# A change to a kernel

A Trainium2 kernel in raw Bass. Each change is traced through the code before it is run; then its result is given, and at the end why.

## The inputs

From the reference program:

~~~python
D_MODEL = 1024
BATCH = 1
SEQ = 512
DEPTH = 1
N_MIXERS = 3
RMS_EPS = 1e-6
RW_HEAD = 64
RW_HEADS = D_MODEL // RW_HEAD
RW_DECAY_LORA = 64
RW_AAA_LORA = 64
RW_GATE_LORA = 128
RW_LNX_EPS = 64e-5
RW_N_MIX = 6
SC_WIDTH = 3
LRU_WIDTH = D_MODEL
LRU_HEADS = 4
LRU_BLOCK = LRU_WIDTH // LRU_HEADS
LRU_CONV = 4
LRU_C = 8.0
N_EXPERTS = 16
EXPERT_FF = 2 * D_MODEL
CAPACITY_FACTOR = 2
N_LAYERS_A = (DEPTH + N_MIXERS - 1) // N_MIXERS
N_LAYERS_B = (DEPTH + N_MIXERS - 2) // N_MIXERS
N_LAYERS_C = DEPTH // N_MIXERS
kernel_name = "hybrid_rwkv7_shortconv_rglru_ecmoe_encoder"
~~~

The reference program's inputs, by name, type and shape:

~~~text
x: float32 [1, 512, 1024]
norm_mix_g: float32 [1, 1024]
norm_ffn_g: float32 [1, 1024]
router_w: float32 [1, 1024, 16]
exp_w_gate: float32 [1, 16, 1024, 2048]
exp_w_up: float32 [1, 16, 1024, 2048]
exp_w_down: float32 [1, 16, 2048, 1024]
final_norm_g: float32 [1024]
rw_mu: float32 [1, 6, 1024]
rw_w_in: float32 [1, 3, 1024, 1024]
rw_w0: float32 [1, 2, 1024]
rw_w1: float32 [1, 2, 1024, 64]
rw_w2: float32 [1, 2, 64, 1024]
rw_a0: float32 [1, 2, 1024]
rw_a1: float32 [1, 2, 1024, 64]
rw_a2: float32 [1, 2, 64, 1024]
rw_g1: float32 [1, 1024, 128]
rw_g2: float32 [1, 128, 1024]
rw_k_k: float32 [1, 1024]
rw_k_a: float32 [1, 1024]
rw_r_k: float32 [1, 16, 64]
rw_lnx_g: float32 [1, 1024]
rw_lnx_b: float32 [1, 1024]
rw_w_out: float32 [1, 1024, 1024]
sc_w_in: float32 [0, 1024, 3072]
sc_conv_w: float32 [0, 3, 1024]
sc_w_out: float32 [0, 1024, 1024]
lru_w_in: float32 [0, 1024, 2048]
lru_conv_w: float32 [0, 4, 1024]
lru_conv_b: float32 [0, 1024]
lru_w_a: float32 [0, 2, 4, 256, 256]
lru_b_a: float32 [0, 2, 1024]
lru_w_x: float32 [0, 2, 4, 256, 256]
lru_b_x: float32 [0, 2, 1024]
lru_lambda: float32 [0, 2, 1024]
lru_w_out: float32 [0, 1024, 1024]
~~~

## The kernel

This version passes the check below. Parts that the changes do not touch are left out, as marked.

~~~python
from contextlib import ExitStack
import numpy as np
import concourse.bass as bass
from concourse import mybir
F32 = mybir.dt.float32
ALU = mybir.AluOpType
ACT = mybir.ActivationFunctionType
AX_X = mybir.AxisListType.X
P = 128
D = 1024
SEQ = 512
TILES = SEQ // P
DC = D // P
HEAD = 64
HEADS = D // HEAD
HALF = 512
LORA = 64
EXPERTS = 16
CAP = 2 * SEQ // EXPERTS
FF = 2048
# ... lines 21 to 23 left out
BASE = 16
LEVELS = 2
GIVEN = 1
# ... lines 27 to 30 left out
C_ID, C_CUM, C_SCORE, C_LEVEL, C_EYE, C_TRI, C_ONES, C_HEAD, C_SEL, C_IOTA, C_END = np.cumsum(
# ... lines 32 to 56 left out
def wait_alone(eng, sem, value, tick):
    eng.wait_ge(sem, value)
    eng.sem_inc(tick, 1)
TILE_ORDER = (TILES - 1, *range(TILES - 1))
# ... lines 61 to 67 left out
def head_norm(dve, keep, t):
    chain, head_stat = keep["chain"], keep["head_stat"]
    y3 = keep["y"][:, TILE_ORDER[t], :].rearrange("p (h v) -> p h v", v=HEAD)
    def spread(i):
        return head_stat[:, i, :].unsqueeze(2).to_broadcast([P, HEADS, HEAD])
# ... lines 73 to 92 left out
def build_trunk(nc, io, out):
    scr = {
        name: nc.dram_tensor(f"scratch_{name}", shape, F32, kind="Internal").ap()
# ... lines 96 to 101 left out
    with ExitStack() as ctx:
        keep = {
            "con": ctx.enter_context(nc.sbuf_tensor("con", [P, C_END], F32)),
            "vec": ctx.enter_context(nc.sbuf_tensor("vec", [P, V_END, DC], F32)),
            "gate_low": ctx.enter_context(nc.sbuf_tensor("gate_low", [P, SEQ], F32)),
            "bonus": ctx.enter_context(nc.sbuf_tensor("bonus", [P, TILES, HEADS], F32)),
            "lent": ctx.enter_context(nc.sbuf_tensor("lent_slot", [P, DC, D], F32)),
            "w_out_load": ctx.enter_context(nc.semaphore("w_out_load")),
            "decays_in": ctx.enter_context(nc.semaphore("decays_in")),
            "sp_tick": ctx.enter_context(nc.semaphore("sp_tick")),
            "g2": ctx.enter_context(nc.sbuf_tensor("g2", [P, D], F32)),
            "g2_load": ctx.enter_context(nc.semaphore("g2_load")),
            "head_stat": ctx.enter_context(nc.sbuf_tensor("head_stat", [P, 4, HEADS], F32)),
            **{name: ctx.enter_context(nc.semaphore(name)) for name in ("centred", "squared", "spread_ready", "head_root", "bonus_step", "bonus_done", "lnx_load")},
            "chain": Chain(nc.vector, ctx.enter_context(nc.semaphore("dve_chain"))),
        }
        with nc.sbuf_tensor("y", [P, TILES, D], F32) as y:
# ... lines 119 to 121 left out
            with ExitStack() as moe:
                for name, shape in (("res", [P, TILES, D]), ("slot", [P, TILES, EXPERTS]), ("aff", [P, TILES, EXPERTS])):
                    keep[name] = moe.enter_context(nc.sbuf_tensor(name, shape, F32))
                ring = [moe.enter_context(nc.sbuf_tensor(f"ring{k}", [P, DC, D], F32)) for k in range(RING - 1)]
                keep["ring"] = [*ring[:2], keep["lent"], ring[2]]
                keep["landed"] = [[moe.enter_context(nc.semaphore(f"weights_landed{k}_{half}")) for half in range(2)] for k in range(RING)]
                mix_output(nc, io, scr, keep)
                experts(nc, io, keep, out)
def mix_inputs(nc, io, scr, keep):
    con, vec = keep["con"], keep["vec"]
    ident = con[:, C_ID:C_ID + P]
    with ExitStack() as ctx:
        def sb(name, *shape):
            return ctx.enter_context(nc.sbuf_tensor(name, list(shape), F32))
        def sem(name):
            return ctx.enter_context(nc.semaphore(name))
# ... lines 138 to 151 left out
        stat = sb("stat", P, 3, TILES)
        ps = [ctx.enter_context(nc.psum_tensor(f"mi_ps{i}", [P, HALF], F32)) for i in range(8)]
# ... lines 154 to 174 left out
        def bonus_products(pe, c):
# ... lines 176 to 178 left out
            for t in range(TILES):
                last = pe.matmul(ps[7][:, 4 * t:4 * t + 4], rk[:, P * t:P * t + P], con[:, C_SEL:C_SEL + 4], start=True, stop=True)
# ... lines 181 to 213 left out
        def _(pool):
# ... lines 215 to 230 left out
            for c in range(DC):
                pool.wait_ge(sw_done, c + 1)
                pool.dma_start(scr["sw"][c // TILES, c % TILES], tok[:, c % 2, :]).then_inc(sw_out[c % 2], 16)
                def spill(name, z, src):
                    dst = scr[name] if z is None else scr[name][z]
                    pool.dma_start(dst[:, :, c, :].rearrange("t p s -> p t s"),
                                   src.rearrange("p (t s) -> p t s", s=P)).then_inc(chunk_out, 16)
                if c == DC - 1:
                    pool.wait_ge(proj_mm, 2 * DC - 1)
                    pool.wait_ge(v_scaled, DC)
                    for k in range(DC):
                        pool.tensor_tensor(xm[1][:, k, :], scaled(k), hT[:, k, 1:SEQ + 1], ALU.add).then_inc(v_mixed, 1)
# ... lines 243 to 251 left out
        def _(act):
            for t in range(TILES):
                act.wait_ge(x_load[t], 16)
                act.activation(shift[:, 2 * t:2 * t + 2, :].rearrange("p a b -> p (a b)"), x_in[:, t, :], ACT.Square,
                               accum_out=stat[:, 0, t:t + 1]).then_inc(sq_done, 1)
                act.wait_ge(norm_max, t + 1)
                act.activation(stat[:, 1, t:t + 1], stat[:, 2, t:t + 1], ACT.Sqrt).then_inc(root_done, 1)
            act.wait_ge(low_zero, 1)
            for i, (dst, fn) in enumerate(((tw, ACT.Tanh), (xa, ACT.Copy))):
                act.wait_ge(low_mm, i + 1)
                for z in range(2):
                    rows = slice(LORA * z, LORA * z + LORA)
                    last = act.activation(dst[rows, z, :], ps[i % 2][rows, :], fn)
                last.then_inc(low_ev, 1)
            act.wait_ge(low_mm, 3)
            act.activation(keep["gate_low"][:, :], ps[0][:, :], ACT.Sigmoid).then_inc(low_ev, 1)
            for c in range(DC):
# ... lines 269 to 273 left out
                act.activation(kT[:, :], ps[2][:, :], ACT.Copy).then_inc(kr_ev, 1)
# ... lines 275 to 285 left out
                act.activation(rT[:, :], ps[3][:, :], ACT.Copy).then_inc(kr_ev, 1)
            for k in range(2):
                act.wait_ge(sw_out[k], 16 * TILES)
            for t in range(2):
                act.wait_ge(v_mm, t + 1)
                act.activation(tok[:, t, 0:HALF], ps[t][:, :], ACT.Copy).then_inc(v_ev, 1)
        @block.tensor
        def _(pe):
            pe.wait_ge(ident_load, 32)
            for t in range(TILES):
                pe.wait_ge(h_done, t + 1)
                for g in range(2):
                    for c in range(4):
                        last = pe.transpose(ps[2 * t + g][:, P * c:P * c + P], x_in[:, t, P * (4 * g + c):P * (4 * g + c + 1)], ident)
                    last.then_inc(turned, 1)
            pe.wait_ge(low_load, 16 * 5)
            pe.wait_ge(hT_done, 2 * TILES)
            for i in range(3):
                if i == 2:
                    pe.wait_ge(low_ev, 1)
                for c in range(DC):
                    pe.wait_ge(xm_done, DC * i + c + 1)
                    last = pe.matmul(ps[i % 2][:, :], low_w[:, i, c, :], xm[i % 2][:, c, :], start=c == 0, stop=c == DC - 1)
                last.then_inc(low_mm, 1)
            for c in range(DC):
# ... lines 311 to 321 left out
                for m in range(2):
# ... lines 323 to 325 left out
                    for k in range(DC):
                        if c == 0:
                            pe.wait_ge(xm_done, DC * (3 + m) + k + 1)
                        last = pe.matmul(ps[2 + m][:, :], w_ring[:, q % 2, m, k, P * (c % 2):P * (c % 2) + P],
                                         xm[(3 + m) % 2][:, k, :], start=k == 0, stop=k == DC - 1)
                    last.then_inc(proj_mm, 1)
# ... lines 332 to 345 left out
            for t in range(2):
                for k in range(DC):
                    pe.wait_ge(v_mixed, k + 1)
                    last = pe.matmul(ps[t][:, :], xm[1][:, k, P * t:P * t + P], w_v[:, k, :], start=k == 0, stop=k == DC - 1)
                last.then_inc(v_mm, 1)
            bonus_products(pe, DC - 1)
        @block.vector
        def _(dve):
# ... lines 354 to 356 left out
            for z in range(2):
                other = slice(LORA * (1 - z), LORA * (1 - z) + LORA)
                dve.memset(tw[other, z, :], 0.0)
                last = dve.memset(xa[other, z, :], 0.0)
            last.then_inc(low_zero, 1)
            for t in range(TILES):
                dve.wait_ge(sq_done, t + 1)
                dve.tensor_scalar(stat[:, 2, t:t + 1], stat[:, 0, t:t + 1], 1.0 / D, EPS, ALU.mult, ALU.add).then_inc(norm_max, 1)
                dve.wait_ge(root_done, t + 1)
                chain.link(dve.reciprocal(stat[:, 1, t:t + 1], stat[:, 1, t:t + 1]))
                dve.tensor_scalar(x_in[:, t, :], x_in[:, t, :], stat[:, 1, t:t + 1], None, ALU.mult).then_inc(h_done, 1)
            dve.wait_ge(ident_load, 32)
            for t in range(TILES):
                for g in range(2):
                    dve.wait_ge(turned, 2 * t + g + 1)
                    dve.tensor_tensor(hT[:, 4 * g:4 * g + 4, 1 + P * t:1 + P * t + P], ps[2 * t + g][:, :].rearrange("p (c s) -> p c s", s=P),
                                      vec[:, V_NORM, 4 * g:4 * g + 4].unsqueeze(2).to_broadcast([P, 4, P]), ALU.mult).then_inc(hT_done, 1)
            dve.wait_ge(hT_done, 2 * TILES)
            def mix(i, c):
                dve.scalar_tensor_tensor(out=xm[i % 2][:, c, :], in0=shift[:, c, :], scalar=vec[:, V_MU + MIXES[i], c:c + 1],
                                         in1=hT[:, c, 1:SEQ + 1], op0=ALU.mult, op1=ALU.add).then_inc(xm_done, 1)
# ... lines 378 to 388 left out
            for c in range(DC):
                for h in range(2):
# ... lines 391 to 393 left out
                    cols = slice(HALF * h, HALF * h + HALF)
                    dve.tensor_tensor(tok[:, c % 2, cols], ps[h][:, :], w0_row[:, c // TILES, cols], ALU.add).then_inc(sw_sum, 1)
# ... lines 396 to 401 left out
                dve.scalar_tensor_tensor(out=kk[:, :], in0=kT[:, :], scalar=vec[:, V_KK, c:c + 1], in1=rn[:, :],
                                         op0=ALU.mult, op1=ALU.mult).then_inc(kk_done, 1)
                dve.wait_ge(kk_done, c + 1)
                for z in range(2):
# ... lines 406 to 409 left out
                    last = dve.tensor_tensor(bz[:, z, :], kk[:, :], aT[:, z, :], ALU.mult)
                last.then_inc(keys_done, 1)
# ... lines 412 to 415 left out
                dve.scalar_tensor_tensor(out=rk[:, :], in0=rT[:, :], scalar=vec[:, V_RK, c:c + 1], in1=ts[:, :],
                                         op0=ALU.mult, op1=ALU.mult).then_inc(rk_done, 1)
# ... lines 418 to 420 left out
def recurrence(nc, io, scr, keep):
    con, y = keep["con"], keep["y"]
    ident = con[:, C_ID:C_ID + P]
    with ExitStack() as ctx:
        def sb(name, *shape):
            return ctx.enter_context(nc.sbuf_tensor(name, list(shape), F32))
        def sem(name):
            return ctx.enter_context(nc.semaphore(name))
# ... lines 429 to 440 left out
        S = [[sb(f"S{b}{q}", P, DC, HEAD) for q in range(2)] for b in range(2)]
# ... lines 442 to 447 left out
        pI = [ctx.enter_context(nc.psum_tensor(f"pI{i}", [P, HALF], F32)) for i in range(4)]
# ... lines 449 to 476 left out
        def half(n, q):
            return 1 - q if n % 2 else q
        def rows(e):
# ... lines 480 to 488 left out
        def _(sp):
            def load_decays(n):
                sp.dma_start(IN[:, SW_, :], scr["sw"][n % 2, tile(n)]).then_inc(decays_in, 16)
            def load_streams(n):
                t, b = tile(n), n % 2
                for s, src in ((R_, scr["r"][t]), (KK_, scr["kk"][t]), (BZ_, scr["bz"][b, t]), (KD_, scr["kd"][b, t])):
                    sp.dma_start(IN[:, s, :], src.rearrange("p c s -> p (c s)")).then_inc(streams_in, 16)
            def load_v(n):
                for u in range(2):
                    for e in range(2):
                        src = scr["v"][tile(n)][rows(u), :].rearrange("t (c e v) -> t e c v", e=2, v=HEAD)[:, e]
                        sp.dma_start(UV[n % 2][rows(1 - e), e, :, u, :], src).then_inc(v_in[n % 2], 16)
            def blocks(n):
# ... lines 502 to 504 left out
                for e in range(2):
                    sp.dma_start(square("blocks", 0, e),
                                 SC[n % 3][rows(e), e, :, :, 0:HEAD].rearrange("s c u t -> s (c u) t")).then_inc(blocks_out, 16)
# ... lines 508 to 511 left out
            def inverses(n):
# ... lines 513 to 522 left out
                for a, dst in enumerate((XT[n % 2], X)):
                    for e in range(2):
                        sp.dma_start(dst[rows(e), :, :], square("inverses", a, e)).then_inc(base_in, 16)
# ... lines 526 to 532 left out
            for a in range(2):
                for e in range(2):
                    sp.dma_start(square("inverses", a, e), X[rows(e), :, :]).then_inc(zeroed, 16)
# ... lines 536 to 539 left out
            for t in range(2):
                sp.wait_ge(v_ev, t + 1)
                sp.dma_start(scr["v"][t][:, HALF:D], v_stage[t][:, HALF:D]).then_inc(v_out[t], 16)
# ... lines 543 to 569 left out
            sp.dma_start(v_last, scr["v"][TILE_ORDER[0]]).then_inc(v_in[0], 16)
            sp.dma_start(keep["lnx_b"], io["rw_lnx_b"][0].partition_broadcast(P)).then_inc(keep["lnx_load"], 16)
            sp.wait_ge(prep_dve, UNITS)
            sp.dma_start(keep["lnx_g"], io["rw_lnx_g"][0].partition_broadcast(P)).then_inc(keep["lnx_load"], 16)
            sp.dma_start(keep["g2"][:, :], io["rw_g2"][0]).then_inc(keep["g2_load"], 16)
            sp.wait_ge(prep_keys, UNITS)
            sp.wait_ge(y_mm, 2 * LAST)
            sp.dma_start(keep["lent"][:, :, :], io["rw_w_out"][0].rearrange("(c p) e -> p c e", p=P)).then_inc(keep["w_out_load"], 16)
        @block.gpsimd
        def _(pool):
# ... lines 580 to 583 left out
            def base(n):
# ... lines 585 to 595 left out
                for k in range(BASE - 1):
                    r = k if b else BASE - 1 - k
                    on, cols = (slice(r + 1, BASE), slice(0, r + 1)) if b else (slice(0, r), slice(r, BASE))
# ... lines 599 to 610 left out
        def _(act):
            def decays(n):
                b, k = n % 2, n % 4
                first, last = (P, 0) if b else (0, P)
                for u in range(4):
# ... lines 616 to 624 left out
                    act.activation(p_mid[k][:, cs], two[:, :, first], ACT.Exp, scale=DECAY).then_inc(exp_done, 1)
            def turned_keys(n):
                if n:
                    act.wait_ge(s_mm, steps_summed(n - 1))
                for k in range(4):
                    act.wait_ge(tk_mm, 4 * n + k + 1)
                    act.activation(TK[:, 2 * k:2 * k + 2, :, :].rearrange("p c u s -> p (c u s)"), pS[k % 2][:, :], ACT.Copy).then_inc(tk_ev, 1)
            def negated_r(n, q):
                act.wait_ge(r_mm, 2 * n + q + 1)
                act.activation(RN[:, :, :].rearrange("p c v -> p (c v)"), (pT[0], pI[0])[q][:, :], ACT.Copy, scale=-1.0).then_inc(r_ev, 1)
            def removed(n, q):
                act.wait_ge(u_mm, 2 * n + q + 1)
                act.activation(UV[n % 2][rows(0), 0, :, half(n, q), :], pT[1 - q][rows(0), :].rearrange("p (c v) -> p c v", v=HEAD),
                               ACT.Copy).then_inc(u_ev[0], 1)
            def projected(pieces):
                for k in pieces:
# ... lines 641 to 644 left out
                    act.activation(v_stage[t % 2][:, HALF * h:HALF * h + HALF], pT[k % 2][:, :], ACT.Copy).then_inc(v_ev, 1)
# ... lines 646 to 841 left out
        def _(dve):
# ... lines 843 to 856 left out
            def queries(n, k):
# ... lines 858 to 861 left out
                ins = dve.tensor_tensor(QR[n % 3][:, :, :, rows(k)], IN[:, stream, :].rearrange("p (c u s) -> p c u s", u=2, s=HEAD),
                                         decay[:, :, span].rearrange("p c (u s) -> p c u s", s=HEAD), ALU.mult)
                if k:
                    ins.then_inc(prep_dve, 1)
            def masked(n, g):
                if g == 0 and n >= 3:
                    dve.wait_ge(y_mm, 2 * (n - 2))
                for e in range(2):
                    at = C_SCORE + P * (2 * (n % 2) + e)
                    dve.wait_ge(score_mm, 8 * n + 2 * g + e + 1)
                    dve.tensor_tensor(SC[n % 3][:, e, 2 * g:2 * g + 2, :, :].rearrange("p c u s -> p (c u) s"),
                                      pS[e][:, :].rearrange("p (k s) -> p k s", s=P),
                                      con[:, at:at + P].unsqueeze(1).to_broadcast([P, 4, P]), ALU.mult).then_inc(score_ev, 1)
            def cross(n, level, g, bank, count):
                at = C_LEVEL + HEAD * level
                dve.wait_ge(inv_mm, FILLS * n + count)
                dve.tensor_tensor(W[:, DC * g:DC * g + DC, :], pI[bank][:, :].rearrange("p (k s) -> p k s", s=HEAD),
                                  con[:, at:at + HEAD].unsqueeze(1).to_broadcast([P, DC, HEAD]), ALU.mult).then_inc(inv_ev, 1)
            def add_to(n, buffer, g, bank, count):
                into = buffer[:, DC * g:DC * g + DC, :].rearrange("p k s -> p (k s)")
                dve.wait_ge(inv_mm, FILLS * n + count)
                dve.tensor_tensor(into, into, pI[bank][:, :], ALU.add).then_inc(inv_ev, 1)
            def removed(n, q):
                dve.wait_ge(u_mm, 2 * n + q + 1)
                dve.tensor_copy(UV[n % 2][rows(1), 1, :, half(n, q), :], pT[1 - q][rows(1), :].rearrange("p (c v) -> p c v", v=HEAD))\
                   .then_inc(u_ev[1], 1)
            def add_state(n, q):
# ... lines 889 to 896 left out
                dve.tensor_tensor(into, S[b][q][:, :, :].rearrange("p c v -> p (c v)"), pT[q][:, :], ALU.add).then_inc(s_ev, 1)
            def add_y(n, e):
                dve.wait_ge(y_mm, 2 * n + e + 1)
                into = y[:, tile(n), :].rearrange("p (c e v) -> p c e v", e=2, v=HEAD)[:, :, e, :]
                src = pI[2 + e][:, :].rearrange("p (c v) -> p c v", v=HEAD)
                if n < TILES:
                    ins = dve.tensor_copy(into, src)
                else:
                    ins = dve.tensor_tensor(into, into, src, ALU.add)
# ... lines 906 to 917 left out
            for n in range(UNITS):
# ... lines 919 to 950 left out
                    add_state(n, 1)
                    masked(n + 2, 2)
                add_y(n, 0)
                if ahead:
                    masked(n + 2, 3)
                add_y(n, 1)
                if ahead:
                    b = n % 2
                    chain.link(dve.tensor_tensor(step_on[:, :], p_end[n % 4][:, :], p_mid[(n + 2) % 4][:, :], ALU.mult))
                    dve.wait_ge(s_ev, 2 * n + 2)
                    dve.tensor_tensor(S[b][0][:, :, :], carry[b][:, :, :], step_on[:, :].unsqueeze(2).to_broadcast([P, DC, HEAD]),
# ... lines 962 to 980 stand in the diff
def mix_output(nc, io, scr, keep):
    con, y, res, bonus = keep["con"], keep["y"], keep["res"], keep["bonus"]
    ident = con[:, C_ID:C_ID + P]
    with ExitStack() as ctx:
        def sb(name, *shape):
            return ctx.enter_context(nc.sbuf_tensor(name, list(shape), F32))
        def sem(name):
            return ctx.enter_context(nc.semaphore(name))
        w_out = keep["ring"][2]
        lent = keep["ring"][3]
        rows = lent[:, 0:3, :]
        g2, v_in, unread = keep["g2"], lent[:, 4:6, :], lent[:, 7, :]
        keep["squares"], keep["lnx_g"], keep["lnx_b"] = lent[:, 6, :], rows[:, 0, :], rows[:, 1, :]
        w_router = sb("w_router", P, DC, EXPERTS)
        turned_in = sb("turned_in", P, DC, P)
        h2T = sb("h2T", P, DC, P)
        stat = sb("mo_stat", P, 4, TILES)
        prob = sb("prob", P, TILES, EXPERTS)
        soft = sb("soft", P, 3, TILES)
        affT, work = sb("affT", EXPERTS, SEQ), sb("work", EXPERTS, 2, SEQ)
        top8 = sb("top8", EXPERTS, 2, 8)
        mask = sb("mask", P, TILES, EXPERTS)
        ps = [ctx.enter_context(nc.psum_tensor(f"mo_ps{i}", [P, HALF], F32)) for i in range(8)]
        v_load = [sem(f"mo_v_load{k}") for k in range(2)]
        router_load, x_load = sem("router_load"), sem("mo_x_load")
        gate_mm, gated = sem("gate_mm"), sem("gated")
        turn1, turn1_ev, out_mm, added = sem("turn1"), sem("turn1_ev"), sem("out_mm"), sem("added")
        res_squared, res_mean, res_root = sem("res_squared"), sem("res_mean"), sem("res_root")
        h2_done, turn2, turn2_ev, logit_mm = sem("h2_done"), sem("turn2"), sem("turn2_ev"), sem("logit_mm")
        shifted, exped, prob_done = sem("shifted"), sem("exped"), sem("prob_done")
        aff_turn, mask_done, mask_turn, mask_ev, count_mm = (sem(n) for n in ("aff_turn", "mask_done", "mask_turn", "mask_ev", "count_mm"))
        block = ctx.enter_context(nc.Block())
        @block.sync
        def _(sp):
            def load_block(m):
                for half in range(2):
                    load_half_block(sp, io, keep, 0, m, m, half)
            def load_v(t):
                if t >= 3:
                    sp.wait_ge(gated, 2 * (t - 1))
                sp.dma_start(v_in[:, t % 2, :], scr["v"][TILE_ORDER[t]]).then_inc(v_load[t % 2], 16)
            load_v(1)
            for name in ("lnx_g", "lnx_b"):
# ... lines 1024 to 1030 stand in the diff
            load_block(1)
            sp.wait_ge(out_mm, 2 * TILES)
            load_block(2)
            sp.wait_ge(h2_done, TILES)
            load_block(3)
        @block.gpsimd
        def _(pool):
            for t in range(1, TILES):
                pool.wait_ge(v_load[t % 2], 16 * ((t + 1) // 2))
                add_bonus(pool, keep, t, v_in[:, t % 2, :])
        @block.scalar
        def _(act):
            def first(t):
# ... lines 1044 to 1046 left out
                for g in range(2):
                    act.wait_ge(turn1, 2 * t + g + 1)
                    act.activation(turned_in[:, 4 * g:4 * g + 4, :].rearrange("p c s -> p (c s)"), ps[2 + g][:, :], ACT.Copy).then_inc(turn1_ev, 1)
            def second(t):
                act.wait_ge(added, 2 * t + 2)
                act.activation(unread, res[:, TILE_ORDER[t], :], ACT.Square, accum_out=stat[:, 0, t:t + 1]).then_inc(res_squared, 1)
                act.wait_ge(res_mean, t + 1)
                act.activation(stat[:, 2, t:t + 1], stat[:, 1, t:t + 1], ACT.Sqrt).then_inc(res_root, 1)
                if t:
                    act.wait_ge(logit_mm, t)
                for g in range(2):
                    act.wait_ge(turn2, 2 * t + g + 1)
                    act.activation(h2T[:, 4 * g:4 * g + 4, :].rearrange("p c s -> p (c s)"), ps[2 + g][:, :], ACT.Copy).then_inc(turn2_ev, 1)
            first(0)
            for t in range(1, TILES):
                first(t)
# ... lines 1063 to 1068 left out
        def _(pe):
            def gate(t):
                for h in range(2):
                    if t:
                        pe.wait_ge(gated, 2 * (t - 1) + h + 1)
                    pe.matmul(ps[h][:, :], keep["gate_low"][:, P * TILE_ORDER[t]:P * TILE_ORDER[t] + P], g2[:, HALF * h:HALF * h + HALF],
                              start=True, stop=True).then_inc(gate_mm, 1)
            def turn(t, turned):
                for g in range(2):
                    for c in range(4):
                        k = 4 * g + c
                        mm = pe.transpose(ps[2 + g][:, P * c:P * c + P], y[:, TILE_ORDER[t], P * k:P * k + P], ident)
                    mm.then_inc(turned, 1)
            def project(t, h):
                if t:
                    pe.wait_ge(added, 2 * (t - 1) + h + 1)
                for c in range(DC):
                    mm = pe.matmul(ps[4 + h][:, :], turned_in[:, c, :], w_out[:, c, HALF * h:HALF * h + HALF], start=c == 0, stop=c == DC - 1)
                mm.then_inc(out_mm, 1)
            def turn_h2(t):
                pe.wait_ge(h2_done, t + 1)
                turn(t, turn2)
            def logits(t):
                pe.wait_ge(turn2_ev, 2 * t + 2)
                for c in range(DC):
                    mm = pe.matmul(ps[6][:, EXPERTS * TILE_ORDER[t]:EXPERTS * TILE_ORDER[t] + EXPERTS], h2T[:, c, :], w_router[:, c, :], start=c == 0, stop=c == DC - 1)
# ... lines 1095 to 1097 left out
            for t in range(TILES):
# ... lines 1099 to 1101 left out
                turn(t, turn1)
# ... lines 1103 to 1111 left out
                if t:
                    if t == 1:
                        pe.wait_ge(router_load, 16)
# ... lines 1115 to 1118 left out
            for t in range(TILES):
                mm = pe.transpose(ps[7][0:EXPERTS, P * t:P * t + P], keep["aff"][:, t, :], ident)
            mm.then_inc(aff_turn, 1)
            pe.wait_ge(mask_done, 1)
            for t in range(TILES):
                mm = pe.transpose(ps[6][:, EXPERTS * t:EXPERTS * t + EXPERTS], affT[:, P * t:P * t + P], ident[0:EXPERTS, 0:EXPERTS])
            mm.then_inc(mask_turn, 1)
            pe.wait_ge(mask_ev, 1)
            pe.matmul(ps[7][:, 0:TILES * EXPERTS], con[:, C_TRI:C_TRI + P], mask[:, :, :].rearrange("p t e -> p (t e)"), start=True, stop=False)
            for t in range(TILES - 1):
                later = ps[7][:, EXPERTS * (t + 1):EXPERTS * TILES].rearrange("p (t e) -> p t e", e=EXPERTS)
                mm = pe.matmul(later, con[:, C_ONES:C_ONES + P], mask[:, t:t + 1, :].to_broadcast([P, TILES - 1 - t, EXPERTS]),
# ... lines 1131 to 1133 left out
        def _(dve):
            chain = keep["chain"]
            def first(t):
                yt = y[:, TILE_ORDER[t], :]
# ... lines 1138 to 1140 left out
                for h in range(2):
                    cols = slice(HALF * h, HALF * h + HALF)
                    dve.wait_ge(gate_mm, 2 * t + h + 1)
                    dve.tensor_tensor(yt[:, cols], yt[:, cols], ps[h][:, :], ALU.mult).then_inc(gated, 1)
            def second(t):
                rest = res[:, TILE_ORDER[t], :]
                if t == 0:
                    dve.wait_ge(x_load, 16 * 2)
                for h in range(2):
                    cols = slice(HALF * h, HALF * h + HALF)
                    dve.wait_ge(out_mm, 2 * t + h + 1)
                    dve.tensor_tensor(rest[:, cols], rest[:, cols], ps[4 + h][:, :], ALU.add).then_inc(added, 1)
                dve.wait_ge(res_squared, t + 1)
# ... lines 1154 to 1161 stand in the diff
            for t in range(1, TILES):
                first(t)
                second(t - 1)
            second(TILES - 1)
            dve.wait_ge(logit_mm, TILES)
            logits = ps[6][:, 0:TILES * EXPERTS].rearrange("p (t e) -> p t e", e=EXPERTS)
            chain.link(dve.tensor_reduce(soft[:, 0, :], logits, AX_X, ALU.max))
            dve.tensor_tensor(prob[:, :, :], logits, spread_soft(0), ALU.subtract).then_inc(shifted, 1)
            dve.wait_ge(exped, 1)
            chain.link(dve.tensor_reduce(soft[:, 1, :], prob[:, :, :], AX_X, ALU.add))
            chain.link(dve.reciprocal(soft[:, 2, :], soft[:, 1, :]))
            dve.tensor_tensor(keep["aff"][:, :, :], prob[:, :, :], spread_soft(2), ALU.mult).then_inc(prob_done, 1)
            dve.wait_ge(aff_turn, 1)
            chain.link(dve.tensor_copy(work[:, 0, :], ps[7][0:EXPERTS, :]))
# ... lines 1176 to 1180 left out
            dve.tensor_copy(mask[:, :, :].rearrange("p t e -> p (t e)"), ps[6][:, 0:TILES * EXPERTS]).then_inc(mask_ev, 1)
            dve.wait_ge(mask_ev, 1)
            dve.wait_ge(count_mm, 1)
            slot = keep["slot"][:, :, :].rearrange("p t e -> p (t e)")
            chain.link(dve.tensor_tensor(slot, ps[7][:, 0:TILES * EXPERTS], mask[:, :, :].rearrange("p t e -> p (t e)"), ALU.mult))
def experts(nc, io, keep, out):
    con, h2, res, ring, landed = keep["con"], keep["y"], keep["res"], keep["ring"], keep["landed"]
    ident = con[:, C_ID:C_ID + P]
    with ExitStack() as ctx:
        def sb(name, *shape):
            return ctx.enter_context(nc.sbuf_tensor(name, list(shape), F32))
        def sem(name):
# ... lines 1193 to 1206 stand in the diff
        gate_mm, up_mm, silu_done, hid_done = sem("e_gate_mm"), sem("up_mm"), sem("silu_done"), sem("e_hid_done")
        hid_turn, hid_ev = sem("hid_turn"), sem("hid_ev")
        down_mm, down_ev = sem("down_mm"), sem("down_ev")
        scat_mm, scat_add = sem("scat_mm"), sem("scat_add")
        row_load, norm_squared, norm_mean, norm_root, normed, stored = (
            sem(f"final_{n}") for n in ("row_load", "squared", "mean", "root", "normed", "stored"))
        sp_tick = keep["sp_tick"]
        norm_row = hid[:, :, :].rearrange("p j f -> p (j f)")
        unread = xin[:, :, :, :].rearrange("p c e s -> p (c e s)")
        DONE = 2 * TILES * (EXPERTS - 1) + GIVEN
        EARLY = slice(0, TILES - 1)
        norm_stat = sb("norm_stat", P, 4, TILES)
        out_t = out.rearrange("b (t p) d -> (b t) p d", p=P)
        PAIRS = EXPERTS // 2
        PER = 2 * WEIGHT_BLOCKS
        TURNS = PER // RING
        block = ctx.enter_context(nc.Block())
        @block.sync
        def _(sp):
            def body(i, last):
                for m in range(RING, PER if last else PER + RING):
                    slot = m % RING
                    e = 2 * i + m // WEIGHT_BLOCKS
                    before = m - RING
# ... lines 1231 to 1237 stand in the diff
            with sp.Fori(0, PAIRS - 1) as i:
                body(i, False)
            body(PAIRS - 1, True)
            sp.wait_ge(hid_turn, 2 * EXPERTS + GIVEN)
            sp.dma_start(norm_row, io["final_norm_g"].partition_broadcast(P)).then_inc(row_load, 16)
            for t in range(TILES):
                sp.wait_ge(normed, t + 1)
                sp.dma_start(out_t[t], res[:, t, :]).then_inc(stored, 16)
            sp.wait_ge(stored, 16 * TILES)
        @block.tensor
# ... lines 1248 to 1284 stand in the diff
                        for c in range(4):
                            mm = pe.transpose(pX[j][:, P * c:P * c + P], hid[:, j, :].rearrange("p (h f c) -> p h c f", h=2, c=2)[:, c // 2, c % 2, :], ident)
                        mm.then_inc(hid_turn, 1)
                    def down(j):
                        pe.wait_ge(hid_ev, 2 * n + j + 1 + GIVEN)
                        if j == 0:
                            pe.wait_ge(down_ev, 2 * n + GIVEN)
                        for half in range(2):
                            w = half_block(e, 4 + j, half)
                            for c in (2 * half, 2 * half + 1):
                                for h in range(2):
                                    for s in range(2):
# ... lines 1297 to 1354 stand in the diff
                    act.wait_ge(norm_squared, t)
                act.activation(unread, res[:, t, :], ACT.Square, accum_out=norm_stat[:, 0, t:t + 1]).then_inc(norm_squared, 1)
                if t == TILES - 2:
                    act.wait_ge(norm_mean, 1)
                    act.activation(norm_stat[:, 2, EARLY], norm_stat[:, 1, EARLY], ACT.Sqrt).then_inc(norm_root, 1)
            act.wait_ge(norm_mean, 2)
            act.activation(norm_stat[:, 2, TILES - 1:TILES], norm_stat[:, 1, TILES - 1:TILES], ACT.Sqrt).then_inc(norm_root, 1)
        @block.vector
        def _(dve):
# ... lines 1364 to 1375 stand in the diff
                    dve.wait_ge(scat_turn, n + GIVEN)
# ... lines 1377 to 1394 stand in the diff
                dve.wait_ge(norm_root, k + 1)
                keep["chain"].link(dve.reciprocal(norm_stat[:, 3, ts], norm_stat[:, 2, ts]))
                dve.wait_ge(row_load, 16)
                for t in tiles:
                    dve.scalar_tensor_tensor(out=res[:, t, :], in0=res[:, t, :], scalar=norm_stat[:, 3, t:t + 1], in1=norm_row,
                                             op0=ALU.mult, op1=ALU.mult).then_inc(normed, 1)
_INS = ["x", "norm_ffn_g", "router_w", "exp_w_gate", "exp_w_up", "exp_w_down", "final_norm_g", "rw_w_in", "rw_w0", "rw_w1",
        "rw_w2", "rw_a1", "rw_a2", "rw_g1", "rw_g2", "rw_lnx_g", "rw_lnx_b", "rw_w_out"]
def kernel(**inputs):
    import concourse.bacc as bacc
    from concourse.bass_utils import run_bass_kernel_spmd
    nc = bacc.Bacc("TRN2", target_bir_lowering=False, num_devices=1)
    arrays, io = {}, {}
    def give(name, a):
        a = np.ascontiguousarray(a)
        arrays[f"in_{name}"] = a
        io[name] = nc.dram_tensor(f"in_{name}", a.shape, mybir.dt.from_np(a.dtype), kind="ExternalInput").ap()
    for name in _INS:
        give(name, inputs[name])
    rows = np.concatenate([np.asarray(inputs[n]).reshape(-1, D)
                           for n in ("norm_mix_g", "rw_mu", "rw_a0", "rw_k_k", "rw_k_a", "rw_r_k")], axis=0)
    give("vectors", rows.reshape(V_END, DC, P).transpose(2, 0, 1))
    give("consts", constants())
    out = nc.dram_tensor("out", (1, SEQ, D), F32, kind="ExternalOutput").ap()
    build_trunk(nc, io, out)
    r = run_bass_kernel_spmd(nc, [arrays], core_ids=[0])
    return r.results[0]["out"]
~~~

## The check

Each version is built for the chip and then run in the instruction-level simulator with its race detector on. The run must end, and the outputs must be finite and agree with the reference within bounds. A version can fail by a data race, a semaphore race, a deadlock, NaN or inf, wrong values, a read of memory that it has not written, or a refusal by the build. The simulator fills memory that was never written with NaN and refuses most reads of bytes that still belong to an earlier tile.

## Change 1, to the kernel above

~~~diff
--- before.py
+++ after.py
@@ -962,19 +962,17 @@
                                       ALU.mult).then_inc(state_ready, 1)
 WEIGHT_BLOCKS = 6
 RING = 4
-def weight_block(io, expert, m):
-    half = slice(D * (m // 2), D * (m // 2) + D) if m < 4 else slice(D * (m - 4), D * (m - 4) + D)
-    if m < 4:
-        w = io["exp_w_gate" if m % 2 == 0 else "exp_w_up"]
-        return w[0, bass.ds(expert, 1), :, half].rearrange("a (c p) f -> p (a c) f", p=P)
-    return None
+def up_rows(io, expert, m, half):
+    w = io["exp_w_gate" if m < 2 else "exp_w_up"]
+    k = 4 * (m % 2) + 2 * half
+    return w[0, bass.ds(expert, 1), :, :].rearrange("a (p k) f -> p (a k) f", p=P)[:, k:k + 2, :]
 def down_rows(io, expert, j, half):
     rows = io["exp_w_down"][0, bass.ds(expert, 1), D * j:D * j + D, :]
     return rows.rearrange("a (s h p c) d -> p (a s) h (c d)", s=2, h=2, p=P)[:, :, half, :]
 def load_half_block(sp, io, keep, expert, m, slot, half):
     ks = slice(DC // 2 * half, DC // 2 * half + DC // 2)
     if m < 4:
-        src, dst = weight_block(io, expert, m)[:, ks, :], keep["ring"][slot][:, ks, :]
+        src, dst = up_rows(io, expert, m, half), keep["ring"][slot][:, ks, :].rearrange("p (k f) d -> p k (f d)", k=2)
     else:
         src, dst = down_rows(io, expert, m - 4, half), keep["ring"][slot][:, ks, :].rearrange("p (s c) d -> p s (c d)", s=2)
     sp.dma_start(dst, src).then_inc(keep["landed"][slot][half], 16)
@@ -1024,7 +1022,7 @@
                 sp.dma_start(keep[name], io[f"rw_{name}"][0].partition_broadcast(P)).then_inc(keep["lnx_load"], 16)
             sp.dma_start(rows[:, 2, :], io["norm_ffn_g"][0].partition_broadcast(P)).then_inc(x_load, 16)
             sp.dma_start(res[:, :, :], io["x"].rearrange("b (t p) d -> p (b t) d", p=P)).then_inc(x_load, 16)
-            sp.dma_start(w_router[:, :, :], io["router_w"][0].rearrange("(c p) e -> p c e", p=P)).then_inc(router_load, 16)
+            sp.dma_start(w_router[:, :, :], io["router_w"][0].rearrange("(p c) e -> p c e", p=P)).then_inc(router_load, 16)
             load_v(2)
             load_block(0)
             load_v(3)
@@ -1154,8 +1152,9 @@
                 dve.tensor_scalar(stat[:, 1, t:t + 1], stat[:, 0, t:t + 1], 1.0 / D, EPS, ALU.mult, ALU.add).then_inc(res_mean, 1)
                 dve.wait_ge(res_root, t + 1)
                 chain.link(dve.reciprocal(stat[:, 3, t:t + 1], stat[:, 2, t:t + 1]))
-                dve.scalar_tensor_tensor(out=y[:, TILE_ORDER[t], :], in0=rest, scalar=stat[:, 3, t:t + 1], in1=rows[:, 2, :],
-                                         op0=ALU.mult, op1=ALU.mult).then_inc(h2_done, 1)
+                dve.scalar_tensor_tensor(out=y[:, TILE_ORDER[t], :].rearrange("s (k p) -> s p k", p=P),
+                                         in0=rest.rearrange("s (p k) -> s p k", p=P), scalar=stat[:, 3, t:t + 1],
+                                         in1=rows[:, 2, :].rearrange("s (p k) -> s p k", p=P), op0=ALU.mult, op1=ALU.mult).then_inc(h2_done, 1)
             def spread_soft(i):
                 return soft[:, i, :].unsqueeze(2).to_broadcast([P, TILES, EXPERTS])
             first(0)
@@ -1193,14 +1192,13 @@
             return ctx.enter_context(nc.semaphore(name))
         pick = sb("pick", P, TILES, 2, CAP)
         gated_pick = sb("gated_pick", P, TILES, 2, CAP)
-        scatter = sb("scatter", P, SEQ)
+        scatter = sb("scatter", P, 2, SEQ)
         xin = sb("xin", P, DC, 2, CAP)
-        silu = sb("silu", P, HALF)
+        silu = sb("silu", P, 2, HALF)
         hid = sb("hid", P, 2, HALF)
         hidT = sb("hidT", P, 2, 4, P)
         yexp = sb("yexp", P, D)
-        pG, pU = (ctx.enter_context(nc.psum_tensor(n, [P, HALF], F32)) for n in ("pG", "pU"))
-        pD, pX, pO = ([ctx.enter_context(nc.psum_tensor(f"{n}{i}", [P, HALF], F32)) for i in range(2)] for n in ("pD", "pX", "pO"))
+        pG, pU, pD, pX = ([ctx.enter_context(nc.psum_tensor(f"{n}{i}", [P, HALF], F32)) for i in range(2)] for n in ("pG", "pU", "pD", "pX"))
         picked, gate_picked = sem("picked"), sem("gate_picked")
         gath_mm, gath_ev = sem("gath_mm"), sem("gath_ev")
         scat_turn, scat_ev = sem("scat_turn"), sem("scat_ev")
@@ -1231,7 +1229,7 @@
                     n, kind = 2 * i + before // WEIGHT_BLOCKS, before % WEIGHT_BLOCKS
                     for half in range(2):
                         if kind < 4:
-                            wait_alone(sp, (gate_mm, up_mm)[kind % 2], 4 * n + 2 * (kind // 2) + half + 1, sp_tick)
+                            wait_alone(sp, (gate_mm, up_mm)[kind // 2], 4 * n + 2 * (kind % 2) + half + 1, sp_tick)
                         else:
                             wait_alone(sp, down_mm, 4 * n + 2 * (kind - 4) + half + 1, sp_tick)
                         load_half_block(sp, io, keep, e, m % WEIGHT_BLOCKS, slot, half)
@@ -1248,37 +1246,39 @@
         def _(pe):
             for given in (gath_mm, scat_turn, hid_turn):
                 pe.sem_inc(given, GIVEN)
-            def body(i):
+            def gather(i, g):
+                for c in range(4):
+                    k = 4 * g + c
+                    for t in range(TILES):
+                        mm = pe.matmul(pX[g][:, P * c:P * c + P], h2[:, t, P * k:P * k + P],
+                                       pick[:, t].rearrange("p e s -> p (e s)"), start=t == 0, stop=t == TILES - 1)
+                mm.then_inc(gath_mm, 1)
+            def spread(n, e):
+                pe.wait_ge(down_ev, 2 * n + 2 + GIVEN)
+                pe.wait_ge(scat_ev, n + 1 + GIVEN)
+                for u in range(2 * TILES):
+                    t, h = u // 2, u % 2
+                    if u >= 2:
+                        pe.wait_ge(scat_add, 2 * TILES * n + u - 1 + GIVEN)
+                    pe.matmul(pG[h][:, :], scatter[:, e, P * t:P * t + P], yexp[:, HALF * h:HALF * h + HALF], start=True,
+                              stop=True).then_inc(scat_mm, 1)
+            def body(i, first=False, last=False):
                 def half_block(e, m, half):
                     n = WEIGHT_BLOCKS * e + m
                     slot = n % RING
                     pe.wait_ge(landed[slot][half], 16 * (TURNS * i + n // RING + 1))
                     return ring[slot]
-                def gather(g):
-                    pe.wait_ge(gath_ev, 2 * i + GIVEN)
-                    pe.wait_ge(scat_ev, 2 * i + GIVEN)
-                    pe.wait_ge(hid_ev, 4 * i + GIVEN)
-                    for c in range(4):
-                        k = 4 * g + c
-                        for t in range(TILES):
-                            mm = pe.matmul(pX[g][:, P * c:P * c + P], h2[:, t, P * k:P * k + P],
-                                           pick[:, t].rearrange("p e s -> p (e s)"), start=t == 0, stop=t == TILES - 1)
-                    mm.then_inc(gath_mm, 1)
-                pe.wait_ge(picked, i + 1)
-                gather(0)
                 for e in range(2):
                     n = 2 * i + e
-                    def up_down(which, psum, m):
+                    def up_block(which, psum, m):
                         for half in range(2):
-                            w = half_block(e, m, half)
-                            if e == 0 and m == 0:
-                                if half == 1:
-                                    gather(1)
-                                pe.wait_ge(gath_ev, 2 * i + half + 1 + GIVEN)
-                            for k in range(DC // 2 * half, DC // 2 * half + DC // 2):
-                                for s in range(2):
-                                    mm = pe.matmul(psum[HEAD * s:HEAD * s + HEAD, :], xin[:, k, e, :], w[:, k, HALF * s:HALF * s + HALF],
-                                                   start=k == 0, stop=k == DC - 1)
+                            w = half_block(e, m, half)[:, :, :].rearrange("p k d -> p (k d)")
+                            for r in (2 * half, 2 * half + 1):
+                                k = 4 * (m % 2) + r
+                                for f in range(4):
+                                    s = f % 2
+                                    mm = pe.matmul(psum[f // 2][HEAD * s:HEAD * s + HEAD, :], xin[:, k, e, :],
+                                                   w[:, FF * r + HALF * f:FF * r + HALF * f + HALF], start=k == 0, stop=k == DC - 1)
                             mm.then_inc(which, 1)
                     def turn(j):
                         pe.wait_ge(hid_done, 2 * n + j + 1 + GIVEN)
@@ -1297,58 +1297,76 @@
                                         mm = pe.matmul(pD[h][HEAD * s:HEAD * s + HEAD, :], hidT[:, j, c, HEAD * s:HEAD * s + HEAD],
                                                        w[:, 4 * half + 2 * s + c % 2, HALF * h:HALF * h + HALF], start=j == 0 and c == 0, stop=j == 1 and c == 3)
                             mm.then_inc(down_mm, 1)
+                    if first and e == 0:
+                        pe.wait_ge(picked, 1)
+                        for g in range(2):
+                            gather(0, g)
+                    if e == 0:
+                        pe.wait_ge(gath_ev, 2 * i + 2 + GIVEN)
                     pe.wait_ge(silu_done, 2 * n + GIVEN)
-                    up_down(gate_mm, pG, 0)
+                    if not first:
+                        pe.wait_ge(scat_add, 2 * TILES * (n - 1) + GIVEN)
+                    up_block(gate_mm, pG, 0)
                     pe.wait_ge(gate_picked, n + 1 + GIVEN)
+                    pe.wait_ge(hid_ev, 2 * n + GIVEN)
                     for t in range(TILES):
                         mm = pe.transpose(pX[0][:, P * t:P * t + P], gated_pick[:, t].rearrange("p e s -> p (e s)"), ident)
                     mm.then_inc(scat_turn, 1)
+                    up_block(gate_mm, pG, 1)
                     pe.wait_ge(hid_done, 2 * n + GIVEN)
-                    up_down(up_mm, pU, 1)
-                    pe.wait_ge(silu_done, 2 * n + 1 + GIVEN)
-                    up_down(gate_mm, pG, 2)
+                    for m in (2, 3):
+                        up_block(up_mm, pU, m)
+                    pe.wait_ge(silu_done, 2 * n + 2 + GIVEN)
+                    if not (first and e == 0):
+                        spread(n - 1, 1 - e)
                     pe.wait_ge(scat_ev, n + 1 + GIVEN)
-                    turn(0)
-                    up_down(up_mm, pU, 3)
-                    down(0)
-                    turn(1)
-                    down(1)
-                    pe.wait_ge(down_ev, 2 * n + 2 + GIVEN)
-                    for u in range(2 * TILES):
-                        t, h = u // 2, u % 2
-                        if u >= 2:
-                            pe.wait_ge(scat_add, 2 * TILES * n + u - 1 + GIVEN)
-                        else:
-                            pe.wait_ge(scat_add, 2 * TILES * n + GIVEN)
-                        pe.matmul(pO[h][:, :], scatter[:, P * t:P * t + P], yexp[:, HALF * h:HALF * h + HALF], start=True,
-                                  stop=True).then_inc(scat_mm, 1)
-            with pe.Fori(0, PAIRS) as i:
+                    if e == 1 and not last:
+                        pe.wait_ge(picked, i + 2)
+                        for g in range(2):
+                            gather(i + 1, g)
+                    for j in range(2):
+                        if e == 1 and not last:
+                            pe.wait_ge(gath_ev, 2 * i + 2 + j + 1 + GIVEN)
+                        turn(j)
+                    for j in range(2):
+                        down(j)
+            body(0, first=True)
+            with pe.Fori(1, PAIRS - 1) as i:
                 body(i)
+            body(PAIRS - 1, last=True)
+            spread(EXPERTS - 1, 1)
         @block.scalar
         def _(act):
             for given in (gath_ev, scat_ev, hid_ev, silu_done, down_ev):
                 act.sem_inc(given, GIVEN)
-            def body(i):
+            def gathered(i):
                 for g in range(2):
                     act.wait_ge(gath_mm, 2 * i + g + 1 + GIVEN)
                     act.activation(xin[:, 4 * g:4 * g + 4].rearrange("p c e s -> p (c e s)"), pX[g][:, :], ACT.Copy).then_inc(gath_ev, 1)
+            def body(i, first=False, last=False):
                 for e in range(2):
                     n = 2 * i + e
+                    act.wait_ge(scat_turn, n + 1 + GIVEN)
+                    if not first:
+                        act.wait_ge(scat_mm, 2 * TILES * (n - 1))
+                    act.activation(scatter[:, e, :], pX[0][:, :], ACT.Copy).then_inc(scat_ev, 1)
+                    act.wait_ge(gate_mm, 4 * n + 4)
+                    act.wait_ge(hid_done, 2 * n + GIVEN)
                     for j in range(2):
-                        act.wait_ge(gate_mm, 4 * n + 2 * j + 2)
-                        act.wait_ge(hid_done, 2 * n + j + GIVEN)
-                        act.activation(silu[:, :], pG[:, :], ACT.Silu).then_inc(silu_done, 1)
-                        if j == 0:
-                            act.wait_ge(scat_turn, n + 1 + GIVEN)
-                            act.activation(scatter[:, :], pX[0][:, :], ACT.Copy).then_inc(scat_ev, 1)
+                        act.activation(silu[:, j, :], pG[j][:, :], ACT.Silu).then_inc(silu_done, 1)
+                    if e == 1 and not last:
+                        gathered(i + 1)
                     for j in range(2):
                         act.wait_ge(hid_turn, 2 * n + j + 1 + GIVEN)
                         act.activation(hidT[:, j].rearrange("p c s -> p (c s)"), pX[j][:, :], ACT.Copy).then_inc(hid_ev, 1)
                     act.wait_ge(down_mm, 4 * n + 4)
                     for h in range(2):
                         act.activation(yexp[:, HALF * h:HALF * h + HALF], pD[h][:, :], ACT.Copy).then_inc(down_ev, 1)
-            with act.Fori(0, PAIRS) as i:
+            gathered(0)
+            body(0, first=True)
+            with act.Fori(1, PAIRS - 1) as i:
                 body(i)
+            body(PAIRS - 1, last=True)
             for t in range(TILES):
                 act.wait_ge(scat_add, DONE + 2 * t + 2)
                 if t:
@@ -1364,12 +1382,17 @@
             for given in (hid_done, scat_add, gate_picked):
                 dve.sem_inc(given, GIVEN)
             iota = con[:, C_IOTA:C_IOTA + CAP]
-            def body(i):
-                dve.wait_ge(gath_mm, 2 * i + GIVEN)
-                dve.wait_ge(gate_picked, 2 * i + GIVEN)
+            def choose(i):
                 dve.tensor_tensor(pick[:, :, :, :], iota.unsqueeze(1).unsqueeze(1).to_broadcast([P, TILES, 2, CAP]),
                                   keep["slot"][:, :, bass.ds(2 * i, 2)].unsqueeze(3).to_broadcast([P, TILES, 2, CAP]),
                                   ALU.is_equal).then_inc(picked, 1)
+            def add_spread(n):
+                for u in range(2 * TILES):
+                    t, h = u // 2, u % 2
+                    dve.wait_ge(scat_mm, 2 * TILES * n + u + 1)
+                    cols = res[:, t, HALF * h:HALF * h + HALF]
+                    dve.tensor_tensor(cols, cols, pG[h][:, :], ALU.add).then_inc(scat_add, 1)
+            def body(i, first=False, last=False):
                 dve.wait_ge(picked, i + 1)
                 for e in range(2):
                     n = 2 * i + e
@@ -1377,18 +1400,23 @@
                     dve.tensor_tensor(gated_pick[:, :, :, :], pick[:, :, e:e + 1, :].to_broadcast([P, TILES, 2, CAP]),
                                       keep["aff"][:, :, bass.ds(n, 1)].unsqueeze(3).to_broadcast([P, TILES, 2, CAP]),
                                       ALU.mult).then_inc(gate_picked, 1)
+                    if e == 1 and not last:
+                        dve.wait_ge(gath_mm, 2 * i + 2 + GIVEN)
+                        dve.wait_ge(gate_picked, n + 1 + GIVEN)
+                        choose(i + 1)
+                    dve.wait_ge(silu_done, 2 * n + 2 + GIVEN)
+                    dve.wait_ge(up_mm, 4 * n + 4)
+                    dve.wait_ge(hid_turn, 2 * n + GIVEN)
                     for j in range(2):
-                        dve.wait_ge(silu_done, 2 * n + j + 1 + GIVEN)
-                        dve.wait_ge(up_mm, 4 * n + 2 * j + 2)
-                        dve.wait_ge(hid_turn, 2 * n + GIVEN)
-                        dve.tensor_tensor(hid[:, j, :], silu[:, :], pU[:, :], ALU.mult).then_inc(hid_done, 1)
-                    for u in range(2 * TILES):
-                        t, h = u // 2, u % 2
-                        dve.wait_ge(scat_mm, 2 * TILES * n + u + 1)
-                        cols = res[:, t, HALF * h:HALF * h + HALF]
-                        dve.tensor_tensor(cols, cols, pO[h][:, :], ALU.add).then_inc(scat_add, 1)
-            with dve.Fori(0, PAIRS) as i:
+                        dve.tensor_tensor(hid[:, j, :], silu[:, j, :], pU[j][:, :], ALU.mult).then_inc(hid_done, 1)
+                    if not (first and e == 0):
+                        add_spread(n - 1)
+            choose(0)
+            body(0, first=True)
+            with dve.Fori(1, PAIRS - 1) as i:
                 body(i)
+            body(PAIRS - 1, last=True)
+            add_spread(EXPERTS - 1)
             for k, (ts, tiles) in enumerate(((EARLY, range(TILES - 1)), (slice(TILES - 1, TILES), (TILES - 1,)))):
                 dve.wait_ge(norm_squared, tiles[-1] + 1)
                 dve.tensor_scalar(norm_stat[:, 1, ts], norm_stat[:, 0, ts], 1.0 / D, EPS, ALU.mult, ALU.add).then_inc(norm_mean, 1)
~~~

### Trace

1. Hunks in order.
 - `up_rows`, `load_half_block`: expert weight rows are split `(p k)`. A block holds 4 rows k of one matrix at full FF width; blocks 0,1 are gate and 2,3 are up.
 - `router_w`: split `(p c)`.
 - h2 write: `y` columns are permuted.
 - Experts buffers: `scatter` and `silu` are doubled. PSUM is pG, pU, pD, pX with two banks each; pO is gone.
 - SP: `(gate_mm, up_mm)[kind // 2]`.
 - PE: spread of expert n-1 is deferred into expert n and lands in pG. The gather for pair i+1 moves into pair i. The first and last trips are peeled.
 - ACT: `gathered`, and both silu calls after all gate blocks.
 - DVE: `choose`, `add_spread`, peeled trips.

2. Layout. Does every consumer follow the new order d = 8p + k? The h2 write gives y[s, 128k+p] = value[s, 8p+k], with `in0` and the norm row both viewed `(p k)`. `turn` transposes columns P*k, so h2T[p, k] is row 8p+k, matching `w_router`. `gather` reads `h2[:, t, P*k:P*k+P]`, so xin[p, k] is also row 8p+k, matching `up_rows`. All four agree.

3. Weight block addressing. For half=1, m=1, k = 4+2 = 6 and rows 6,7 land in ring columns 4..7. PE reads r = 2,3 at `FF * r` = 4096, 6144, the same bytes, with k = 4+r = 6,7. `f` gives psum[f//2] at partition 64*(f%2), so pG[j] half s holds FF columns 512*(2j+s), which is what `hid[:, j]` expects. The DMA shapes are both [128, 2, 2048].

4. Accumulation groups. `start=k == 0` fires once per bank and 64-partition half. The Trainium skill's PSUM page makes the cleared region one bank times the written quadrants, so s=0 (quadrants 0,1) and s=1 (2,3) stay independent. The transposes between the two gate blocks go to pX.

5. Ring release. `gate_mm` gains 4 per expert from kinds 0,1 and `up_mm` 4 from kinds 2,3. SP waits 4n + 2*(kind%2) + half + 1, so kind 1 half 1 waits 4n+4 on `gate_mm`, its last reader. PE consumes blocks 0..5 in load order.

6. Space. PSUM is 4 names × 2 banks = 8. SBUF grows by 2048 + 2048 = 4096 bytes. The printed tensors live in `experts` are: gate_low 2048, bonus 256, lent 32768, g2 4096, head_stat 256, y 16384, res 16384, slot and aff 512, ring 98304, together 171008. The local ones are 2048+2048+4096+4096+4096+4096+4096+4096+64 = 28736. That makes 199744 against about 212992 usable, leaving 13248 for `con` and `vec`. Their sizes are left out, so the total cannot be formed; no refusal follows from it.

7. pX and pick. At n = 2i+1, are the banks free for gather(i+1)? pX[0] held the scatter transpose, released by `scat_ev, n + 1 + GIVEN`. pX[1] held turn(1) of n-1, released by `hid_ev, 2 * n + GIVEN`. `choose(i + 1)` overwrites `pick` after gather i (`gath_mm, 2 * i + 2 + GIVEN`) and after its own `gate_picked, n + 1 + GIVEN`. PE waits `picked, i + 2`. `turn(j)` waits for gath_ev. xin is rewritten only after a gather that PE issued behind that expert's up matmuls; that page's matmul order carries this.

8. silu, hid, pU. ACT rewrites silu after `hid_done, 2 * n + GIVEN`. PE restarts pU behind the same count. DVE rewrites hid after `hid_turn, 2 * n + GIVEN`. For n=0 these are the GIVEN ticks alone.

9. scatter and yexp. ACT writes scatter[:, e] after `scat_mm, 2 * TILES * (n - 1)`, that is after spread(n-2), the last user of that half. At i=0 neither half has an earlier user. yexp is rewritten after `down_mm, 4 * n + 4`, which PE issues after spread(n-1).

10. Cycle check at n=1. PE needs silu_done 5, which ACT gives after the gate blocks. Spread(0) needs scat_add from DVE, which runs after hid(1); that needs only up_mm and silu. No cycle appears, and the gather waits follow the same direction.

11. pG between spreads and gate blocks, in a middle trip n=4. Spread(2) ran in n=3, so adds total 8*3 = 24 and gate block 0 waits `scat_add, 2 * TILES * (n - 1) + GIVEN` = 25. Spread(3) then starts after silu_done 2n+2. Its u=0,1 need no scat_add wait of their own, because the gate-block wait already covered spread(2).

12. Last trip: does the same cover hold for `spread(EXPERTS - 1, 1)`? In n=15 PE runs spread(14) into pG. Its u=6 waits scat_add 112+5+1 = 118 and its u=7 waits 119, so the adds of u=6 (bank pG[0]) and u=7 (pG[1]) are not awaited there. Then come turn, down, and the final spread, with no gate block between. Its waits are `down_ev` 33 and `scat_ev` 17; its u=0 and u=1 have no scat_add wait, since the old `else: pe.wait_ge(scat_add, 2 * TILES * n + GIVEN)` is removed. A wait for 121 would be the one required.

13. Does another path order it? After spread(14), PE waits hid_done 32 and 33, but DVE issues both hid operations before `add_spread(n - 1)`. hid_ev and down_ev come from ACT, which in this trip waits on hid_turn, down_mm and, from DVE, only hid_done 31. The landed semaphores come from DMAs whose SP waits are on PE counts. None depends on spread(14)'s adds of u=6 and u=7. u=2 waits 122, but u=0 and u=1 have already written. So the PE write of pG[0] and the DVE read of pG[0] for spread(14) u=6 are unordered, and likewise pG[1] with u=7.

14. Weighing. In time, the adds probably finish during the down matmuls, so values would likely hold. The missing order is nevertheless present on every schedule, and the race detector is on. The same page demands a semaphore guard per bank and quadrant between engines. No earlier fault was found. The forecast is a data race on pG at the final spread.

Verdict before the run: it fails with a data race (chance of passing: 8 in 100).

### Result

The version failed with a data race.

~~~text
PsumBankConflict: PSUM bank conflict (core 0): PE WRITE(pG0) and the earlier DVE READ(pG0) both use PSUM bank 0, partitions 0-31, and nothing orders them: the earlier instruction is DVE instruction #700 and engine PE is only synchronized with DVE instructions through #699.
Prior Instruction I-8735 : DVE TensorTensor wait:S[scat_mm]>=119 out=[dt.float32@res_set+3072:[[4096, 128], [1, 512]]] in=[dt.float32@res_set+3072:[[4096, 128], [1, 512]], dt.float32@pG0_set:[[512, 128], [1, 512]]] op=AluOpType.add  update:S[scat_add]++1
Current Instruction I-8333 :  PE Matmult wait:S[scat_ev]>=17 out=[dt.float32@pG0_set:[[512, 128], [1, 512]]] in=[dt.float32@yexp_set:[[1024, 128], [1, 512]], dt.float32@scatter_set+512:[[1024, 128], [1, 128]]] start_tensor_calc=True stop_tensor_calc=True tile_size=(128, 128) tile_position=(0, 0)  update:S[scat_mm]++1
~~~

## Trying a fix

Step 12 found it: I-8333 is the final spread's first matmul, waiting only `scat_ev` 17, while I-8735 (`scat_mm` 119) is the add of spread(14)'s u=6 reading pG0. The repair supplies `scat_add` 121 before the final spread, covering pG1 and u=7 too.

~~~diff
--- before.py
+++ after.py
@@ -1335,4 +1335,5 @@
                 body(i)
             body(PAIRS - 1, last=True)
+            pe.wait_ge(scat_add, 2 * TILES * (EXPERTS - 1) + GIVEN)
             spread(EXPERTS - 1, 1)
         @block.scalar
~~~

The wait counts GIVEN plus 120 adds, so both pG banks are read before the final spread writes. DVE makes those adds after hid(15), needing only spread(14)'s matmuls, already issued, so no deadlock follows. Earlier spreads stay covered by the gate-block wait. No space changes. The remaining risk is a fault after this point or a wrong value in the new layouts, which steps 2 to 5 found consistent. Chance of passing: 91 in 100.

The patched version passed the check.

The passing run confirms the added wait, though the patched version was not run on a chip. It cures the fault and keeps the change. It gives up one overlap: u=0 needs only 120, the add of u=6, yet also waits for that of u=7. The cause's "waiting only `scat_ev` 17" describes the matmul's own wait: `spread` first waits `down_ev` 33. No other peeled stage shows the gap.

## Why change 1 failed

Before the change, `else: pe.wait_ge(scat_add, 2 * TILES * n + GIVEN)` guarded the first two matmuls of every spread. The deciding rule is the message's: two engines use one PSUM bank and nothing orders them. The Trainium skill's PSUM page states that such accesses, when they meet in one bank and quadrant at the same time, collide and can corrupt data. The hazard is real, but whether a chip would overlap them across the turns and down matmuls is not run.

The trace in hindsight. The forecast was right. Steps 12 and 13 decided it: the counts 118, 119, 122 and the missing 121 recount correctly.

Step 10 is false in one clause: hid(1) "needs only up_mm and silu". The DVE also waits `hid_turn, 2 * n + GIVEN` = 3, and before it `choose(1)` waits `gath_mm` 3 and `gate_picked` 3. The PE and the DVE supply these earlier, so no cycle follows.

Step 6 left the total open for want of the sizes of `con` and `vec`; the version was built and run, which settles that doubt. Step 14's guess that the adds "probably finish during the down matmuls" is not run. The patched version's pass settles the layout and cycle checks of steps 2, 3 and 10 in the simulator.

To carry over. When a loop's stage is deferred into the next trip and a shared wait moves to that trip's next user of the PSUM bank, check the peeled stage after the loop, where that next user no longer stands in between.
